# A change to a kernel

A Trainium2 kernel in raw Bass. Each change is traced through the code before it is run; then its result is given, and at the end why.

## The inputs

From the reference program:

~~~python
D_MODEL = 1024
BATCH = 1
SEQ = 256
DEPTH = 1
D_PLE = 256
RWKV_WIDTH = D_MODEL // 2
RWKV_HEAD = 64
RWKV_HEADS = RWKV_WIDTH // RWKV_HEAD
DECAY_LORA = 64
AAA_LORA = 64
GATE_LORA = 128
GN_EPS = RWKV_HEAD * 1e-5
DIFF_WIDTH = D_MODEL // 2
DIFF_HEADS = 4
DIFF_HEAD_DIM = DIFF_WIDTH // DIFF_HEADS // 2
SUBLN_EPS = 1e-5
Q_BLOCK = 128
D_FF = 4 * D_MODEL
NORM_EPS = 1e-6
RWKV_COLS = 3 * RWKV_WIDTH + DECAY_LORA + AAA_LORA + GATE_LORA
ATTN_COLS = 3 * DIFF_WIDTH
GATE_COLS = 2 * D_MODEL
IN_COLS = RWKV_COLS + ATTN_COLS + GATE_COLS
DEPTH_2 = 2
HEAD_DIM = 64
N_HEADS = D_MODEL // HEAD_DIM
D_MIX = N_HEADS * HEAD_DIM
H_A = N_HEADS // 2
H_B = N_HEADS - H_A
H_C = N_HEADS // 2
H_D = N_HEADS - H_C
D_FF_2 = 256 * ((8 * D_MODEL + 3 * 256 - 1) // (3 * 256))
FFN_RES_WEIGHT = 0.5
MOBA_BLOCK = 256
MOBA_TOPK = 3
MOBA_Q_BLOCK = 64
DILATED_BRANCHES = ((128, 1), (512, 4), (2048, 16))
ROPE_THETA = 10000.0
RMS_EPS = 1e-6
N_EVEN = (DEPTH_2 + 1) // 2
def setup_inputs(seed=0):
    out = dict(first_inputs(seed))
    for name, value in second_inputs(seed + 1).items():
        if name != "x":
            out[name + "_2"] = value
    return out
def setup_inputs(seed=0):
    import zlib
    import numpy as np
    out = dict(_drawn_inputs(seed))
    spreads = {}
    factors = {'rwkv_w2': 8.0,
     'rwkv_a0': 3.825,
     'rwkv_a2': 4.428,
     'rwkv_k_k': 7.146,
     'rwkv_k_a': 3.362,
     'rwkv_lnx_w': 3.559,
     'rwkv_lnx_b': 8.0,
     'lam_k1': 2.771,
     'lam_k2': 4.343,
     'norm_ple_g': 8.0,
     'norm_ffn1_2': 4.858,
     'norm_mix_2': 3.583,
     'g_q_b_2': 8.0,
     'g_k_b_2': 8.0,
     'b_f_2': 3.969,
     'g_q_c_2': 8.0,
     'g_k_c_2': 22.07,
     'g_q_d_2': 24.315,
     'g_k_d_2': 23.197,
     'norm_ffn2_2': 5.701}
    for name, (base, spread) in spreads.items():
        noise = np.random.default_rng([zlib.crc32(name.encode()), seed]).standard_normal(out[name].shape)
        drawn = base * np.exp(spread * noise) if base else spread * noise
        out[name] = jnp.asarray(drawn.astype(out[name].dtype))
    for name, factor in factors.items():
        out[name] = (out[name] * factor).astype(out[name].dtype)
    return out
~~~

## The kernel

This version passes the check below. Parts that the changes do not touch are left out, as marked.

~~~python
import math
from contextlib import ExitStack
import numpy as np
import concourse.bass as bass
from concourse import mybir
F = mybir.dt.float32
R = mybir.dt.float32r
ALU = mybir.AluOpType
ACT = mybir.ActivationFunctionType
AX = mybir.AxisListType
S = 256
D = 1024
# ... lines 13 to 36 left out
        per = PIECE // w
# ... lines 38 to 77 left out
    at, n = {}, 0
    for name, w in COLS:
        at[name] = n
# ... lines 81 to 87 left out
    at, n = {}, 0
    for name, w in CONSTS:
        at[name] = (n, w)
# ... lines 91 to 93 left out
    at, n = const_at()
# ... lines 95 to 101 left out
    same = t // 16 == n // 16
# ... lines 103 to 134 left out
    at, n = {}, 0
    for name, w in SMALL:
        at[name] = (n, w)
# ... lines 138 to 141 left out
        self.sem = sem
# ... lines 143 to 149 left out
        self.at = {}
# ... lines 151 to 162 left out
def program(nc, ws, xin, pin, colsin, constin, smallin, rowin, out):
# ... lines 164 to 167 left out
    with ExitStack() as ctx:
# ... lines 169 to 186 left out
        full = [sem(f"bank_full{i}") for i in range(8)]
        free = [sem(f"bank_free{i}") for i in range(8)]
# ... lines 189 to 201 left out
        rwkv_v = Named(sem("rwkv_dve"))
# ... lines 203 to 250 left out
        class Arena:
            def __init__(self, start=0):
                self.p = arena0 + start
            def __call__(self, shape, dt=F):
                size = 4 * int(np.prod(shape[1:]))
                names[0] += 1
                t = at(f"a{names[0]}", shape, dt, self.p)
                self.p += (size + 31) // 32 * 32
                assert self.p <= arena_end, (self.p - arena0, arena_end - arena0)
                return t
            def here(self):
                return self.p - arena0
        banks = [ctx.enter_context(nc.psum_tensor(f"ps{i}", [128, 512], F)) for i in range(8)]
        def K(name, rows=128):
# ... lines 265 to 275 left out
        ident = K("ident")
# ... lines 277 to 282 left out
        def b4(sl):
            return banks[sl.b][:, :].rearrange("p (u n) -> p u n", u=4)
        def b8(sl):
            return banks[sl.b][:, :].rearrange("p (u n) -> p u n", u=8)
        def first4(sl):
            return banks[sl.b][:, 0:256].rearrange("p (u n) -> p u n", u=4)
# ... lines 289 to 292 left out
        ar = Arena()
# ... lines 294 to 297 left out
        AR = ar([128, 4, 2, 2, 128])
        BT = ar([128, 4, 2, 128])
        KT = ar([128, 4, 2, 128])
# ... lines 301 to 319 left out
        YT = BT[:, :, :, :].rearrange("p c b n -> p c (b n)")
        BK0 = Arena(8 * 4 * S)([128, 2, 512])
        BKN = [[BK0[:, 0, :], BK0[:, 1, :]], [nt[0][:, :], nt[1][:, :]]]
        sw_ar, cum_ar, EP_ar, aa_ar, kk_ar, sq_ar = [Arena(keep + n * 16 * S) for n in range(6)]
        SS = [None] + [cum_ar([128, 4, 64]) for _ in range(3)]
        ub_ar = Arena(14 * 4 * S)
        far_ar = Arena(vend + 3 * 16 * S)
        def two(ar_):
# ... lines 328 to 333 stand in the diff
        oaL = Arena(vend + 4 * 16 * S)([128, 4, S], R)
        dar = Arena(vend)
        qT = dar([128, 4, S])
        kTt = dar([128, 4, S])
        vN = dar([128, 2, 512])
        obH = Arena(vend)([128, 4, S], R)
        obL = Arena(vend + 16 * S)([128, 4, S], R)
        gB = Arena(0)([128, 8, S])
# ... lines 342 to 349 left out
        gar = Arena(16 * 1024)
# ... lines 351 to 353 left out
        fa = Arena(0)
# ... lines 355 to 362 left out
        sgt = Arena(0)([128, 2, D])
        ga_ = Arena(0)
# ... lines 365 to 372 left out
        ta = Arena(0)
        amH = ta([128, 8, S], R)
        amL = ta([128, 8, S], R)
        Q = ta([128, 8, S])
        KK = ta([128, 8, S])
# ... lines 378 to 382 left out
        fg_rep = Arena(ta.here())([8, 128])
# ... lines 384 to 409 left out
        def emit(kind, **fields):
            for eng in [k for k in fields if k in due]:
                cur[0] = max(cur[0], due[eng]) + fields.pop(eng)
                due[eng] = cur[0]
                cur[0] += HANDOVER
            fields["kind"] = kind
            script.append(fields)
            return fields
        def take(scratch=False):
            b = idle_banks.pop(0)
            uses[b] += 1
            fills[b] += not scratch
            cur[0] = max(cur[0], bank_due[b])
            return Slot(b, uses[b], fills[b])
        def give(sl):
            idle_banks.append(sl.b)
            bank_due[sl.b] = cur[0]
# ... lines 427 to 429 left out
        def room(n):
            while len(idle_banks) < n:
                yield None
# ... lines 433 to 485 left out
        def cols_step(i, j, u, k, nk, src, slot, needs, wide=False):
# ... lines 487 to 531 left out
        def wide_piece(name, layer, c, needs, begin, evac):
# ... lines 533 to 535 left out
            sls = []
# ... lines 537 to 550 left out
        def wide_runs(name, layer, c, needs, begin, evac):
# ... lines 552 to 555 left out
            sls = [take(), take()]
# ... lines 557 to 566 left out
        runs = [0]
        def wide_two(jobs, needs):
            i0 = next_piece[0]
            sls = {}
# ... lines 571 to 598 left out
        def rows_mat(name, layer, kts, c, width, src, needs, evac, holds=False):
# ... lines 600 to 628 left out
        def rows_into_x(name, layer, kts, src, needs, evac, nm, have=None, turn=0):
# ... lines 630 to 722 left out
        class Norm:
# ... lines 724 to 784 left out
            def rows(self):
# ... lines 786 to 937 left out
        state = {}
# ... lines 939 to 972 left out
        def rwkv_keys():
# ... lines 974 to 984 left out
            for u, sl in enumerate(sums):
# ... lines 986 to 988 left out
            while "table" not in state:
# ... lines 990 to 1002 left out
            while "decays" not in state:
                yield None
            yield "dve"
            rwkv_v.mark("beta", "ab")
            emit("alpha_beta", dve=3.7)
            state["ab"] = cur[0]
# ... lines 1009 to 1013 left out
            rwkv_v.mark("rho", "fade", "rk")
            emit("rho", dve=2.7)
            yield from have(7)
            for q in range(2):
                yield "pe"
                yield from room(1)
                sl = take()
# ... lines 1021 to 1025 left out
            for u in range(2):
                yield "pe"
                yield from room(1)
                sl = take()
# ... lines 1030 to 1033 left out
            state["bonus"] = sl
            for blk in range(2):
                for n in range(2):
                    yield "pe"
                    yield from room(1)
                    sl = take()
                    emit("bk_turn", pe=0.37, n=n, blk=blk, slot=sl, bonus=state["bonus"])
                    yield "act"
# ... lines 1042 to 1047 stand in the diff
            if blk == 1:
                yield from have(7)
            at_ = {}
            def score(l, r, v, outs, over=None):
                yield "pe", state["ab"]
                yield from room(2)
                sls = [take(), take()]
                emit("score", pe=0.62, slots=sls, blk=blk, l=l, r=r, v=rwkv_v.at[v])
                yield "dve"
                emit("score_out", dve=0.65 * len(outs), slots=sls, blk=blk, outs=outs, over=over)
                for sl in sls:
                    give(sl)
                for dst, _ in outs:
                    at_[dst] = sls[1]
            def prods(*jobs, meet=None):
                sls = []
                at = 0.0
                if meet:
                    state["parts", meet, blk] = [part(l, r) for _, l, r, _, _ in jobs]
                for n, (dst, l, r, plus, over) in enumerate(jobs):
                    if meet and blk == 1:
                        while ("met", meet, n) not in state:
                            yield None
                        sl, at = state["met", meet, n]
                    elif meet:
                        while ("parts", meet, 1) not in state:
                            yield None
                        yield "pe"
                        yield from room(2)
                        sl, other = take(), take()
                        emit("prod", pe=1.09, slot=sl, parts=[(sl, *part(l, r)), (other, *state["parts", meet, 1][n])])
                        state["met", meet, n] = other, cur[0]
                    else:
                        yield "pe"
                        yield from room(1)
                        sl = take()
                        emit("prod", pe=1.09, slot=sl, parts=[(sl, *part(l, r))])
                    sls.append(sl)
                done = {}
                for sl, (dst, l, r, plus, over) in zip(sls, jobs):
                    if plus is None:
                        yield "act", at
                        emit("prod_out", act=0.52, slot=sl, blk=blk, dst=dst, over=done.get(over))
                    else:
                        yield "dve", at
                        emit("prod_add", dve=0.6, slot=sl, blk=blk, dst=dst, plus=plus, at_plus=at_.get(plus))
                    give(sl)
                    done[dst] = sl
                at_.update(done)
            def part(l, r):
                return blk, l, r, at_[l], at_[r]
            def with_eye(dst, src, over):
                yield "dve"
                emit("with_eye", dve=0.62, blk=blk, dst=dst, src=src, at=at_[src], over=at_[over], last=at_.get("eye", 0),
                     v=eye_v.add())
                at_["eye"] = eye_v.n
                at_[dst] = Slot(None, eye_v.n, None)
            yield from score("be", "al", "ab", [(0, "dgt")])
            yield from score("al", "be", "ab", [(1, "dgn"), (2, "ofn")])
            yield from with_eye(5, 0, 0)
            yield from prods((3, 0, 1, None, None), (4, 1, 0, None, None))
            if blk == 0:
                yield from prods((0, 3, 5, 5, None), (1, 4, 3, None, None), (5, 3, 4, None, 0), meet="U4")
                yield from prods((4, 1, 0, 0, None), (3, 5, 1, None, None), meet="U8")
            else:
                yield from with_eye(0, 3, 4)
                yield from prods((0, 0, 5, None, None), (1, 4, 3, None, None), (5, 3, 4, None, 0), meet="U4")
                yield from with_eye(4, 1, 5)
                yield from prods((4, 4, 0, None, None), (3, 5, 1, None, None), meet="U8")
            yield from prods((0, 3, 4, 4, None))
            yield from prods((1, 0, 2, None, None), (3, 2, 0, None, None), meet="M")
# ... lines 1119 to 1125 stand in the diff
            yield from room(1)
            sl = take()
            emit("own", pe=1.08, slot=sl, blk=blk, at=at_[2], vn=state["vn"])
# ... lines 1129 to 1135 stand in the diff
        def rwkv_chain():
            old = None
            for blk in range(2):
                while ("mats", blk) not in state:
                    yield None
                at_ = state["mats", blk]
                for q in range(2):
                    w = state["own", blk]
                    if old:
# ... lines 1145 to 1166 stand in the diff
                        yield from room(1)
                        sl = take()
                        emit("state", pe=1.13, slot=sl, blk=blk, q=q, u=w, bk=state["bk", blk])
                        yield "dve"
                        emit("state_out", dve=0.45 + 0.45 * (old is not None), slot=sl, n=2 * blk + q + 1)
                        give(sl)
                        state["s", 2 * blk + q + 1] = old = sl
                state["solved", blk] = w
        def rwkv_out(blk):
            while ("solved", blk) not in state:
                yield None
            at_ = state["mats", blk]
            yield "pe"
            yield from room(1)
            old = take()
            emit("y_old", pe=0.55 + 0.55 * blk, slot=old, blk=blk, s=state["s", 2 * blk + 1])
            yield "act"
            emit("y_old_out", act=0.5, slot=old, blk=blk)
            give(old)
            yield "pe"
            yield from room(2)
            sls = [take(), take()]
            emit("y", pe=1.14, slots=sls, blk=blk, u=[state["u", blk, q] for q in range(2)], rb=at_[3], rk=at_[4])
            yield "dve"
            emit("y_out", dve=0.73, slots=sls, blk=blk, old=old)
            for sl in sls:
# ... lines 1193 to 1195 left out
            emit("gn_sq", act=0.6, blk=blk, y=sls[1])
            yield "pe"
            yield from room(3)
            a, b, g = take(), take(), take()
# ... lines 1200 to 1299 left out
        def shifts():
            for n in range(len(RWKV_ORDER)):
                while len(to_shift) <= n:
# ... lines 1303 to 1311 left out
        def mixers_fill(nm):
            for p, c in enumerate(RWKV_ORDER):
                def shift(sl, c, nxt, p=p):
                    early.append((p, c, sl, cur[0]))
                    if p == 1:
                        nm.rows()
# ... lines 1318 to 1340 left out
                emit("ga", dve=0.7, slot=sl, n=(c - 3328) // 128)
                state["gA", (c - 3328) // 512] = sl
                if nxt:
                    emit_lo(nxt)
            for c in range(3328, 4352, 256):
                yield from cols_piece("w_in", 0, c, "h", nm.h_needs, ga)
            def gb(sl, c, nxt):
                emit("gb", dve=0.7, slot=sl, n=(c - 4352) // 128)
# ... lines 1349 to 1354 stand in the diff
            while "ob" not in state or "gates" not in state:
                yield None
            def pb(sl, c, nxt):
                emit("pb", dve=0.7, slot=sl, n=c // 128, sig=state["sig", "B", c // 512])
                if nxt:
                    emit_lo(nxt)
            for c in range(0, 1024, 512):
                if c:
                    yield "pe"
                    while "oa" not in state:
# ... lines 1365 to 1411 left out
        def swiglu(n, layer, nm, nxt_nm):
            at_ = {}
# ... lines 1414 to 1439 left out
            straight(rows_into_x(f"ffn{n}_w_down_2", layer, 22, "a", lambda k, b: (ff_v.sem, at_[k]), x_add(by_half),
# ... lines 1441 to 1659 left out
        def tensor_program(e):
            def claim(sl):
                if sl.n > 1:
                    e.wait_ge(free[sl.b], sl.n - 1)
            def read_out(sl):
                e.wait_ge(free[sl.b], sl.n)
            def half(n):
                return slice(64 * n, 64 * n + 64)
# ... lines 1668 to 1677 left out
            for s in script:
# ... lines 1679 to 1837 left out
                elif kind == "v_turn":
                    claim(sl)
                    e.wait_ge(c_ready.sem, 7)
                    for c in range(4):
                        t = e.transpose(banks[sl.b][:, 128 * c:128 * c + 128], vT[:, c, 128 * s["q"]:128 * s["q"] + 128], ident)
                    t.then_inc(full[sl.b], 1)
                elif kind == "bonus":
                    u = s["u"]
                    claim(sl)
                    e.wait_ge(rwkv_v.sem, rwkv_v.at["rk"])
# ... lines 1848 to 1851 left out
                elif kind == "bk_turn":
                    claim(sl)
                    read_out(s["bonus"])
                    e.wait_ge(rwkv_v.sem, rwkv_v.at["kap"])
                    src = (BT, KT)[s["n"]]
                    for c in range(4):
                        t = e.transpose(banks[sl.b][:, 128 * c:128 * c + 128], src[:, c, s["blk"], :], ident)
                    t.then_inc(full[sl.b], 1)
                elif kind == "score":
                    for z in s["slots"]:
                        claim(z)
                    e.wait_ge(rwkv_v.sem, s["v"])
                    side = {"al": AR[:, :, s["blk"], 0, :], "rh": AR[:, :, s["blk"], 1, :], "be": BT[:, :, s["blk"], :],
                            "ka": KT[:, :, s["blk"], :]}
                    l, r = side[s["l"]], side[s["r"]]
                    for i in range(4):
                        for g, q in ((0, 0), (1, 1), (0, 1), (1, 0)):
                            z = s["slots"][g]
                            t = e.matmul(banks[z.b][half(q), 64 * i:64 * i + 64], l[half(g), i, half(q)],
                                         r[half(g), i, half(q)], start=True, stop=True)
                            if i == 3 and (g, q) in ((0, 1), (1, 0)):
                                t.then_inc(full[z.b], 1)
                elif kind == "prod":
                    for z, _, _, _, at_l, at_r in s["parts"]:
                        claim(z)
# ... lines 1877 to 1881 left out
                    for h in range(8):
                        for n, (z, blk, l, r, _, _) in enumerate(s["parts"]):
                            for q in range(2):
                                t = e.matmul(banks[z.b][half(q ^ n), 64 * h:64 * h + 64], TB[blk][l][half(q), h, :],
                                             TB[blk][r][half(q), h, :], start=True, stop=True)
                            if h == 7:
                                t.then_inc(full[z.b], 1)
                elif kind == "own":
                    claim(sl)
                    read_out(s["at"])
                    read_out(s["vn"])
                    for h in range(8):
                        for q in range(2):
                            t = e.matmul(banks[sl.b][half(q), 64 * h:64 * h + 64], TB[s["blk"]][2][half(q), h, :],
                                         VN[half(q), s["blk"], head(h)], start=True, stop=True)
                    t.then_inc(full[sl.b], 1)
                elif kind == "from_state":
# ... lines 1899 to 1904 stand in the diff
                                         AR[half(g), i, s["blk"], 0, half(s["q"])], SS[s["n"]][half(g), i, :],
# ... lines 1906 to 1919 stand in the diff
                    read_out(s["bk"])
                    read_out(s["u"])
                    blk, rows = s["blk"], half(s["q"])
                    for i in range(4):
                        for g in range(2):
                            h = 4 * g + i
                            o = banks[sl.b][half(g), 64 * i:64 * i + 64]
                            e.matmul(o, BKN[blk][1][rows, head(h)], VN[rows, blk, head(h)], start=True, stop=False)
                            t = e.matmul(o, BKN[blk][0][rows, head(h)], TB[blk][1][rows, h, :], start=False, stop=True)
                    t.then_inc(full[sl.b], 1)
                elif kind == "y_old":
                    blk = s["blk"]
                    claim(sl)
                    read_out(s["s"])
                    for q in range(1 - blk, 2):
                        for i in range(4):
                            for g in range(2):
                                c = slice(128 * i + 64 * q, 128 * i + 64 * q + 64)
                                t = e.matmul(banks[sl.b][half(g), c], SS[2 * blk + q][half(g), i, :],
                                             AR[half(g), i, blk, 1, half(q)], start=True, stop=True)
                    t.then_inc(full[sl.b], 1)
                elif kind == "y":
                    blk = s["blk"]
                    for z in s["slots"]:
                        claim(z)
                    for x in s["u"] + [s["rb"], s["rk"]]:
                        read_out(x)
                    for i in range(4):
                        for g in range(2):
                            h = 4 * g + i
                            for q, z in enumerate(s["slots"]):
                                e.matmul(banks[z.b][half(g), 64 * i:64 * i + 64], VN[half(q), blk, head(h)],
                                         TB[blk][4][half(q), h, :], start=True, stop=False)
                            for q, z in enumerate(s["slots"]):
                                t = e.matmul(banks[z.b][half(g), 64 * i:64 * i + 64], TB[blk][1][half(q), h, :],
                                             TB[blk][3][half(q), h, :], start=False, stop=True)
                                if h == 7:
                                    t.then_inc(full[z.b], 1)
                elif kind == "gn_sum":
                    blk, a, b, g = s["blk"], s["a"], s["b"], s["g"]
                    tok = slice(128 * blk, 128 * blk + 128)
                    for x in (a, b, g):
                        claim(x)
# ... lines 1963 to 1969 left out
                elif kind == "d_soft":
                    h = s["h"]
                    for z in s["slots"]:
                        claim(z)
# ... lines 1974 to 2020 left out
                elif kind == "sb_z":
# ... lines 2022 to 2026 left out
                    for c0, k0, q0, q1 in ((0, 0, 0, 256), (256, 128, 128, 256)):
                        for p, z in enumerate(s["slots"]):
                            rows = slice(64 * p, 64 * p + 64)
                            t = e.matmul(banks[z.b][:, c0:c0 + q1 - q0], KK[rows, m, k0:k0 + 128], Q[rows, m, q0:q1],
# ... lines 2031 to 2033 left out
                elif kind == "sb_sum":
                    e.wait_ge(head_v.sem, s["v"])
                    for p, c in enumerate(s["slots"]):
                        claim(c)
                        o = banks[c.b]
                        parts = EH[s["m"] % 2][:, p, :], EL[s["i"]][:, p, :]
                        for n, E in enumerate(parts):
                            e.matmul(o[:, 0:256], ntri, E[:, 0:256], start=n == 0, stop=False)
                        for n, E in enumerate(parts):
                            e.matmul(o[:, 128:256], nones, E[:, 256:384], start=False, stop=n == 1)
                        for n, E in enumerate(parts):
                            t = e.matmul(o[:, 256:384], ntri, E[:, 256:384], start=n == 0, stop=n == 1)
                        t.then_inc(full[c.b], 1)
                elif kind == "soft":
                    m = s["m"]
                    for z in s["slots"]:
                        claim(z)
                    e.wait_ge(s["q_at"][0], s["q_at"][1])
                    e.wait_ge(s["k_at"][0], s["k_at"][1])
                    if s["fg"]:
                        e.wait_ge(fg_v.sem, s["fg"])
                        for p, z in enumerate(s["slots"]):
                            h, rows = 2 * m + p, slice(64 * p, 64 * p + 64)
                            e.matmul(banks[z.b][:, 0:384], bc(selr[rows, h:h + 1], 1, 128), fgb[rows, :], start=True,
                                     stop=False)
                    for q, (a0, a1) in enumerate(((0, 128), (128, 384))):
                        for p, z in enumerate(s["slots"]):
                            rows = slice(64 * p, 64 * p + 64)
                            t = e.matmul(banks[z.b][:, a0:a1], Q[rows, m, 128 * q:128 * q + 128], KK[rows, m, 0:a1 - a0],
# ... lines 2063 to 2065 left out
                elif kind == "soft_turn":
                    e.wait_ge(head_v.sem, s["w"])
                    for p, c in enumerate(s["slots"]):
                        claim(c)
                        for i in range(3):
                            t = e.transpose(banks[c.b][:, 128 * i:128 * i + 128], Eb[s["i"]][:, p, 128 * i:128 * i + 128],
                                            ident)
                        t.then_inc(full[c.b], 1)
                elif kind == "pv":
                    m = s["m"]
                    claim(sl)
                    e.wait_ge(s["et"][0], s["et"][1])
                    e.wait_ge(s["vv"][0], s["vv"][1])
                    for b, c0, q0 in ((0, 0, 0), (1, 256, 128)):
                        for p in range(2):
                            h = 2 * m + p
                            t = e.matmul(banks[sl.b][64 * p:64 * p + 64, q0:256], VV[:, b, 64 * h:64 * h + 64],
                                         ETb[s["i"]][:, p, c0:c0 + 256 - q0], start=b == 0, stop=b == 1)
                    t.then_inc(full[sl.b], 1)
        def scalar_program(e):
            own = [0]
            def ready(sl):
                e.wait_ge(full[sl.b], sl.f)
            def read_out(sl):
                e.wait_ge(free[sl.b], sl.n)
            def after_own():
                own[0] += 1
                e.wait_ge(act_own, own[0])
            e.dma_start(const[:, 0:256], constin[:, 0:256]).then_inc(ident_in, 16)
            e.dma_start(cols[:, :], colsin).then_inc(first_in, 16)
            for s in script:
                kind = s["kind"]
                sl = s.get("slot")
                if kind == "hi":
# ... lines 2100 to 2103 left out
                    n = slice(0 if j else PIECE // 2, PIECE)
                    e.copy(hi[j % NSPL][:, n], raw[j % NRAW][:, n]).then_inc(hi_ready, 1)
                elif kind == "first_hi":
                    n = slice(0, PIECE // 2)
                    e.wait_ge(first_raw, 16)
                    e.copy(hi[0][:, n], raw[0][:, n]).then_inc(first_hi, 1)
                elif kind == "n_part":
                    b, h = s["b"], s["h"]
                    read_out(sl)
                    e.copy(HH[:, 4 * h:4 * h + 4, 128 * b:128 * b + 128], n4[s["n"] % 2]).then_inc(h_hi.sem, 1)
# ... lines 2114 to 2130 left out
                elif kind == "f_stat":
                    b, h = s["b"], s["h"]
                    o = slice(512 * h, 512 * h + 512)
# ... lines 2134 to 2147 left out
                elif kind == "lora_out":
# ... lines 2149 to 2151 left out
                    for u in range(2):
                        o = slice(256 * u, 256 * u + 256)
# ... lines 2154 to 2189 left out
                elif kind == "v_out":
                    ready(sl)
                    e.copy(VN[:, s["q"], :], banks[sl.b][:, :]).then_inc(free[sl.b], 1)
                elif kind == "bk_out":
                    ready(sl)
                    e.copy(BKN[s["blk"]][s["n"]], banks[sl.b][:, :]).then_inc(free[sl.b], 1)
                elif kind == "prod_out":
                    if s["over"]:
                        read_out(s["over"])
                    ready(sl)
                    e.copy(TB[s["blk"]][s["dst"]][:, :, :], b8(sl)).then_inc(free[sl.b], 1)
# ... lines 2201 to 2210 stand in the diff
                    e.copy(YT[:, :, 128 * s["blk"] + first:128 * s["blk"] + 128],
                           b4(sl)[:, :, first:128]).then_inc(free[sl.b], 1)
                elif kind == "gn_sq":
                    blk = s["blk"]
                    read_out(s["y"])
                    e.activation(m2[blk], YT[:, :, 128 * blk:128 * blk + 128], ACT.Square).then_inc(rwkv_a.sem, 1)
                elif kind == "gn_mean":
                    blk = s["blk"]
                    ready(s["b"])
                    e.activation(m1[blk], b4(s["a"]), ACT.Copy, scale=1.0 / 64)
                    e.activation(m2[blk], b4(s["a"]), ACT.Square, scale=1.0 / 64).then_inc(free[s["a"].b], 1)
# ... lines 2222 to 2234 left out
                elif kind == "oa_hi":
                    read_out(s["gated"])
                    e.copy(oaH[:, :, 128 * s["blk"]:128 * s["blk"] + 128], m1[s["blk"]]).then_inc(rwkv_a.sem, 1)
# ... lines 2238 to 2246 left out
                elif kind == "d_turned":
                    ready(sl)
                    e.copy(ETs[:, :], banks[sl.b][:, 0:384]).then_inc(free[sl.b], 1)
# ... lines 2250 to 2258 left out
                elif kind == "d_hi":
                    e.wait_ge(diff_v.sem, s["v"])
                    e.copy(obH[:, s["h"], :], oT[:, :]).then_inc(diff_a.sem, 1)
# ... lines 2262 to 2271 left out
                elif kind == "pa":
                    n = s["n"]
                    e.wait_ge(merge_v.sem, s["v"])
                    e.copy(mH[:, n:n + 2, :], gA[:, n:n + 2, :]).then_inc(merge_a.sem, 1)
                elif kind == "half":
# ... lines 2277 to 2279 left out
                    e.copy(half_to[s["to"]][s["j"]][:, s["u"], :], b2(sl)[:, 1, :]).then_inc(half_a.sem, 1)
                elif kind == "relu":
                    n = s["n"]
                    e.wait_ge(ff_v.sem, s["v_r"])
                    e.copy(sH[:, n:n + 2, :], rl[(n // 2) % 2][:, :, :]).then_inc(ff_a.sem, 1)
                elif kind == "p_split":
                    e.wait_ge(p_in, 16)
                    e.copy(pH[:, :, :], pr[:, :, :]).then_inc(ple_a.sem, 1)
                elif kind == "ple":
                    ready(sl)
                    e.copy(plo[:, s["b"], 512 * s["h"]:512 * s["h"] + 512], banks[sl.b][:, :]).then_inc(free[sl.b], 1)
# ... lines 2291 to 2298 left out
                elif kind == "up":
                    m = s["m"]
                    e.wait_ge(ff_v.sem, s["v_u"])
                    e.copy(aH[:, m:m + 2, :], sgm[s["j"]][:, :, :]).then_inc(ff_a.sem, 1)
# ... lines 2303 to 2316 left out
                elif kind == "qn_out":
                    dst = (Q if s["qk"] == "Q" else KK)[:, s["n0"]:s["n0"] + 4, 128 * s["b"]:128 * s["b"] + 128]
                    ready(sl)
                    e.activation(dst, b4(sl), ACT.Copy, scale=s["scale"]).then_inc(free[sl.b], 1)
# ... lines 2321 to 2325 left out
                elif kind == "fg_w":
                    e.copy(selr[:, 0:8], K("sel"))
                    e.copy(wfh[:, :], SM("wf")).then_inc(fg_a.sem, 1)
# ... lines 2329 to 2336 left out
                elif kind == "sb_log":
                    E, ET = Eb[s["i"]], ETb[s["i"]]
                    for p, z in enumerate(s["slots"]):
                        ready(z)
                        e.copy(ET[:, p, :], banks[z.b][:, 0:384]).then_inc(free[z.b], 1)
# ... lines 2342 to 2348 left out
                elif kind == "sb_hi":
# ... lines 2350 to 2356 left out
                    e.copy(EH[s["m"] % 2][:, :, :], Eb[s["i"]][:, :, :]).then_inc(head_a.sem, 1)
# ... lines 2358 to 2370 left out
                elif kind == "turn_out":
                    for p, c in enumerate(s["slots"]):
                        ready(c)
                        e.copy(ETb[s["i"]][:, p, :], banks[c.b][:, 0:384]).then_inc(free[c.b], 1)
                elif kind == "o_hi":
                    ready(sl)
                    e.copy(amH[:, s["m"], :], banks[sl.b][:, 0:256]).then_inc(head_a.sem, 1)
        def vector_program(e):
            own = [0]
            def ready(sl):
                e.wait_ge(full[sl.b], sl.f)
            def read_out(sl):
                e.wait_ge(free[sl.b], sl.n)
            def after_own():
                own[0] += 1
                e.wait_ge(dve_own, own[0])
# ... lines 2387 to 2399 left out
            def add_halves(s, to):
                kind, j = s["kind"], s.get("j", s.get("n", 0) // 2 % 2)
                for u, x in enumerate((s["other"], s["slot"])):
                    e.wait_ge(half_a.sem, s["halves"][u])
                    e.tensor_tensor(to[:, u, :], b2(x)[:, 0, :], half_to[kind][j][:, u, :], ALU.add).then_inc(free[x.b], 1)
# ... lines 2405 to 2413 left out
            for s in script:
# ... lines 2415 to 2422 left out
                elif kind == "n_part":
# ... lines 2424 to 2430 left out
                    e.tensor_tensor(n4[n % 2], b4(sl), bc(g, 2, 128), ALU.mult).then_inc(free[sl.b], 1)
# ... lines 2432 to 2437 left out
                elif kind == "n_diag":
# ... lines 2439 to 2441 left out
                    e.tensor_scalar(dg[:, 1, :], ident, rstd[1], None, ALU.mult).then_inc(diag_ready.sem, 1)
# ... lines 2443 to 2453 left out
                    e.wait_ge(fin_a.sem, s["row"])
# ... lines 2455 to 2467 left out
                    e.wait_ge(factors.sem, s["at"])
# ... lines 2469 to 2512 left out
                elif kind == "alpha_beta":
                    e.wait_ge(rwkv_v.sem, rwkv_v.at["kk"])
                    e.wait_ge(rwkv_a.sem, rwkv_a.at["in"])
                    e.tensor_tensor(AR[:, :, :, 0, :], kk2, sw2, ALU.mult).then_inc(dve_own, 1)
# ... lines 2517 to 2528 left out
                elif kind == "rho":
                    e.wait_ge(c_ready.sem, 5)
                    e.wait_ge(rwkv_a.sem, max(rwkv_a.at["ep"], rwkv_a.at["emid"]))
                    e.tensor_tensor(AR[:, :, :, 1, :], r2, EP[:, :, :, :], ALU.mult).then_inc(rwkv_v.sem, 1)
# ... lines 2533 to 2545 left out
                elif kind == "score_out":
                    if s["over"]:
                        read_out(s["over"])
                    e.wait_ge(rwkv_v.sem, rwkv_v.at["ab"])
# ... lines 2550 to 2554 left out
                            t = e.tensor_tensor(TB[s["blk"]][dst][:, 4 * g:4 * g + 4, :], first4(z), bm(mask), ALU.mult)
                        t.then_inc(free[z.b], 1)
                    read_out(s["slots"][0])
                elif kind == "with_eye":
                    T = TB[s["blk"]]
# ... lines 2560 to 2563 left out
                    e.tensor_tensor(T[s["dst"]][:, :, :], T[s["src"]][:, :, :], bm("eye", 8),
                                    ALU.add).then_inc(eye_v.sem, 1)
                elif kind == "prod_add":
                    T = TB[s["blk"]]
# ... lines 2568 to 2576 left out
                    e.tensor_tensor(T[s["dst"]][:, :, :], b8(sl), plus, ALU.add).then_inc(free[sl.b], 1)
                elif kind == "from_out":
                    rows = slice(64 * s["q"], 64 * s["q"] + 64)
                    read_out(s["own"])
                    for g, z in enumerate(s["slots"]):
                        w = TB[s["blk"]][1][rows, 4 * g:4 * g + 4, :]
                        ready(z)
                        e.tensor_tensor(w, first4(z)[rows, :, :], w, ALU.add).then_inc(free[z.b], 1)
                    read_out(s["slots"][0])
                elif kind == "y_out":
                    blk = s["blk"]
                    read_out(s["old"])
                    for q, z in enumerate(s["slots"]):
# ... lines 2590 to 2592 left out
                        if 2 * blk + q == 0:
                            e.tensor_copy(y, first4(z)).then_inc(free[z.b], 1)
                        else:
                            e.tensor_tensor(y, first4(z), y, ALU.add).then_inc(free[z.b], 1)
# ... lines 2597 to 2622 left out
                elif kind == "gn_gate":
# ... lines 2624 to 2628 left out
                    e.tensor_tensor(m1[blk], m1[blk], b4(sl), ALU.mult).then_inc(free[sl.b], 1)
# ... lines 2630 to 2765 left out
                elif kind == "qk_a":
                    dst = (Q if s["qk"] == "Q" else KK)[:, s["n"]:s["n"] + 2, :]
                    ready(sl)
                    e.scalar_tensor_tensor(dst, b2(sl), s["scale"], RB2, ALU.mult, ALU.mult).then_inc(free[sl.b], 1)
# ... lines 2770 to 2817 left out
                elif kind == "fg_sum":
# ... lines 2819 to 2826 left out
                    e.tensor_copy(fg_rep[:, :].rearrange("p (o n) -> p o n", o=4),
                                  bc(K("ident", 8)[:, 0:32].rearrange("p (o n) -> p o n", o=1), 1, 4)).then_inc(fg_v.sem, 1)
                elif kind == "fg_out":
# ... lines 2830 to 2833 left out
                    for p in (32, 96):
                        rows = slice(p, p + 32)
                        low = fgb[rows, 128:384]
                        e.tensor_tensor(low, banks[sl.b][rows, 0:256], low.bitcast(F), ALU.subtract).then_inc(
# ... lines 2838 to 2884 left out
        def gpsimd_program(e):
            own = [0]
            def after_own(t):
                t.then_inc(pool_own, 1)
                own[0] += 1
                e.wait_ge(pool_own, own[0])
# ... lines 2891 to 2918 left out
                    e.wait_ge(fin_v.sem, s["sums"])
# ... lines 2920 to 2926 left out
        def sync_program(e):
# ... lines 2928 to 2939 left out
            for s in script:
# ... lines 2941 to 2965 left out
                elif kind == "store":
                    for n, (from_, v) in enumerate(s["x"]):
                        o = slice(512 * (n % 2), 512 * (n % 2) + 512)
                        e.wait_ge(from_, v)
# ... lines 2970 to 3005 left out
    for n, src in (("gq", "g_q_b_2"), ("gk", "g_k_b_2"), ("gqd", "g_q_d_2"), ("gkd", "g_k_d_2")):
# ... lines 3007 to 3032 left out
~~~

## The check

Each version is built for the chip and then run in the instruction-level simulator with its race detector on. The run must end, and the outputs must be finite and agree with the reference within bounds. A version can fail by a data race, a semaphore race, a deadlock, NaN or inf, wrong values, a read of memory that it has not written, or a refusal by the build. The simulator fills memory that was never written with NaN and refuses most reads of bytes that still belong to an earlier tile.

## Change 1, to the kernel above

~~~diff
--- before.py
+++ after.py
@@ -328,6 +328,9 @@
             return [ar_([128, 8, 64]) for _ in range(2)]
         TB = [two(far_ar) + two(far_ar) + two(aa_ar), two(ub_ar) + two(sw_ar) + two(kk_ar)]
         assert ub_ar.here() <= low
+        alpha_ar = Arena(0)
+        for blk in range(2):
+            TB[blk].append(alpha_ar([128, 8, 64]))
         m1 = [TB[blk][4][:, :, :].rearrange("p (c m) n -> p c (m n)", m=2) for blk in range(2)]
         m2 = [TB[blk][5][:, :, :].rearrange("p (c m) n -> p c (m n)", m=2) for blk in range(2)]
         oaH = Arena(vend + 3 * 16 * S)([128, 4, S], R)
@@ -1042,6 +1045,15 @@
                     emit("bk_out", act=0.56, n=n, blk=blk, slot=sl)
                     give(sl)
                     state["bk", blk] = sl
+            for blk in range(2):
+                yield "pe"
+                yield from room(1)
+                sl = take()
+                emit("al_turn", pe=0.37, blk=blk, slot=sl)
+                yield "act"
+                emit("al_out", act=0.56, blk=blk, slot=sl)
+                give(sl)
+                state["al", blk] = sl
         def rwkv_block(blk):
             while "ab" not in state:
                 yield None
@@ -1119,7 +1131,7 @@
             yield from prods((4, 1, 3, "eye", None))
             yield from prods((5, 1, 4, 4, None))
             last = at_[5]
-            while ("bk", 1) not in state:
+            while ("al", 1) not in state:
                 yield None
             yield from score("ka", "al", "kap", [(2, "over")])
             yield "pe"
@@ -1129,7 +1141,18 @@
             yield "act"
             emit("own_out", act=0.6, slot=sl, blk=blk)
             give(sl)
-            state["own", blk] = sl
+            at_[1], at_[6] = sl, state["al", blk]
+            yield from prods((2, 0, 1, None, None), (3, 0, 6, None, None), meet="T")
+            yield from prods((1, 5, 2, None, None), meet="U")
+            state["own", blk] = at_[1]
+            yield "pe"
+            yield from room(1)
+            sl = take()
+            emit("fold", pe=0.55, slot=sl, blk=blk, at=at_[3], at_5=at_[5])
+            yield "act"
+            emit("fold_out", act=0.56, slot=sl, blk=blk)
+            give(sl)
+            state["fold", blk] = sl
             yield from score("be", "rh", "rho", [(3, "incl")])
             yield from score("ka", "rh", "rho", [(4, "incl")], last)
             state["mats", blk] = at_
@@ -1145,22 +1168,13 @@
                         yield "pe"
                         yield from room(2)
                         sls = [take(), take()]
-                        emit("from_state", pe=0.65, slots=sls, blk=blk, q=q, n=2 * blk + q, old=old)
+                        emit("from_state", pe=0.65, slots=sls, blk=blk, q=q, n=2 * blk + q, old=old,
+                             fold=state["fold", blk])
                         yield "dve"
                         emit("from_out", dve=0.76, slots=sls, blk=blk, q=q, own=w)
                         for sl in sls:
                             give(sl)
                         w = sls[1]
-                    for k, (m, src, dst) in enumerate(((0, 1, 2), (5, 2, 1))):
-                        yield "pe"
-                        yield from room(1)
-                        sl = take()
-                        from_, to = q ^ (blk & k), q ^ (blk & 1 - k)
-                        emit("solve", pe=1.05, slot=sl, blk=blk, from_=from_, to=to, m=m, src=src, at_m=at_[m], at_src=w)
-                        yield "act"
-                        emit("solve_out", act=0.57, slot=sl, blk=blk, to=to, dst=dst)
-                        give(sl)
-                        w = sl
                     state["u", blk, q] = w
                     if (blk, q) != (1, 1):
                         yield "pe"
@@ -1349,6 +1363,9 @@
                 state["gB", (c - 4352) // 512] = sl
                 if nxt:
                     emit_lo(nxt)
+            yield "pe"
+            while ("fold", 1) not in state:
+                yield None
             for c in range(4352, 5376, 256):
                 yield from cols_piece("w_in", 0, c, "h", nm.h_needs, gb)
             yield "pe"
@@ -1899,6 +1916,7 @@
                     for z in s["slots"]:
                         claim(z)
                     read_out(s["old"])
+                    read_out(s["fold"])
                     for i in range(4):
                         for g, z in enumerate(s["slots"]):
                             t = e.matmul(banks[z.b][half(s["q"]), 64 * i:64 * i + 64],
@@ -1906,14 +1924,24 @@
                                          start=True, stop=True)
                             if i == 3:
                                 t.then_inc(full[z.b], 1)
-                elif kind == "solve":
+                elif kind == "al_turn":
                     claim(sl)
-                    read_out(s["at_m"])
-                    read_out(s["at_src"])
-                    m, src, rows = TB[s["blk"]][s["m"]], TB[s["blk"]][s["src"]], half(s["from_"])
-                    for h in range(8):
-                        t = e.matmul(banks[sl.b][half(s["to"]), 64 * h:64 * h + 64], m[rows, h, :], src[rows, h, :],
-                                     start=True, stop=True)
+                    e.wait_ge(rwkv_v.sem, rwkv_v.at["ab"])
+                    for c in range(4):
+                        t = e.transpose(banks[sl.b][:, 128 * c:128 * c + 128], AR[:, c, s["blk"], 0, :], ident)
+                    t.then_inc(full[sl.b], 1)
+                elif kind == "fold":
+                    blk = s["blk"]
+                    claim(sl)
+                    read_out(s["at"])
+                    read_out(s["at_5"])
+                    for i in range(4):
+                        for q in range(2):
+                            rows = half(q ^ blk)
+                            for g in range(2):
+                                o = slice(128 * i + 64 * q, 128 * i + 64 * q + 64)
+                                t = e.matmul(banks[sl.b][half(g), o], TB[blk][3][rows, 4 * g + i, :],
+                                             TB[blk][5][rows, 4 * g + i, :], start=True, stop=True)
                     t.then_inc(full[sl.b], 1)
                 elif kind == "state":
                     claim(sl)
@@ -2201,10 +2229,14 @@
                 elif kind == "own_out":
                     ready(sl)
                     e.copy(TB[s["blk"]][1][:, :, :], b8(sl)).then_inc(free[sl.b], 1)
-                elif kind == "solve_out":
-                    rows = slice(64 * s["to"], 64 * s["to"] + 64)
-                    ready(sl)
-                    e.copy(TB[s["blk"]][s["dst"]][rows, :, :], b8(sl)[rows, :, :]).then_inc(free[sl.b], 1)
+                elif kind == "al_out":
+                    e.wait_ge(rwkv_v.sem, rwkv_v.at["rk"])
+                    ready(sl)
+                    e.copy(TB[s["blk"]][6][:, :, :].rearrange("p (g i) d -> p g i d", g=2),
+                           banks[sl.b][:, :].rearrange("p (i g d) -> p g i d", g=2, d=64)).then_inc(free[sl.b], 1)
+                elif kind == "fold_out":
+                    ready(sl)
+                    e.copy(AR[:, :, s["blk"], 0, :], b4(sl)).then_inc(free[sl.b], 1)
                 elif kind == "y_old_out":
                     first = 64 * (1 - s["blk"])
                     ready(sl)
~~~

### Trace

1. The hunks, in order.
 - Layout: `alpha_ar = Arena(0)` appends `TB[0][6]` and `TB[1][6]`, each [128,8,64] fp32, 2048 bytes.
 - `rwkv_keys`: adds `al_turn` (PE) and `al_out` (ACT), one bank each per blk, and `state["al", blk]`.
 - `rwkv_block`: the wait becomes `("al", 1)`. After `own_out` come joint products T and U, then `fold` and `fold_out`.
 - `rwkv_chain`: `solve` and `solve_out` go; `from_state` gains `fold=`.
 - `mixers_fill`: `gb` is held until `("fold", 1)`.
 - PE: new `al_turn` and `fold` bodies, and a wait in `from_state`.
 - ACT: new `al_out` and `fold_out`; the latter writes `AR[:, :, blk, 0, :]`.

2. Space. The new tiles cover arena bytes 0 to 4096. `BK0` starts at 8*4*256 = 8192 and `ub_ar` at 14336, so neither is touched. `gB = Arena(0)([128, 8, S])` covers 0 to 8192 and does overlap. Could `gb` overwrite `TB[1][6]` too early? The last reader of `TB[.][6]` is product T, which precedes `fold` on PE. The `gb` pieces are emitted only after `("fold", 1)`, and the Trainium skill's TensorE page says matmuls start and complete in program order. Data arriving in a `gb` bank therefore implies T has finished reading. Closed.

3. Who used bytes 0 to 4096 before? The lines naming the first arena tiles are left out. `al_out` waits `rwkv_v.at["rk"]`, after the DVE reads in `rho`, and `ready(sl)`, which puts it behind `al_turn`. On PE that follows both `bonus` groups and every `bk_turn`. The printed lines show no later use of those bytes before `gB`.

4. `al_turn` values. `AR[:, c, blk, 0, :]` is [128 channels, 128 tokens]; the transposes give bank[token, 128c + 64g + d]. `al_out` reads `p (i g d) -> p g i d` and writes `p (g i) d`, so head 4g+i receives chunk i, half g. That is the `h = 4 * g + i` of `state`. The wait on "ab" covers the DVE write. The rearranged operands have three free dimensions. Right.

5. Product T: `(2, 0, 1)` and `(3, 0, 6)`. `part` takes `at_[0]`, `at_[1]` (the own slot, reassigned just before) and `at_[6]`, so all entries exist. Block 0 has n=0: rows half(q), output half(q). Block 1 has n=1: rows half(q), output half(1-q), so `TB[1][2]` and `TB[1][3]` come out with halves swapped. The old solve for blk=1, k=0 had from q, to q^1: the same swap. U multiplies `TB[1][5]` and `TB[1][2]`, both swapped, and outputs half(q^1), which restores straight order. The removed k=1 pass also read half(q^1) and wrote q. It agrees.

6. Overwrites. T's copies land on `TB[2]` (last read by `own`) and `TB[3]` (last read by the product `(4, 1, 3, "eye", None)`). Both readers are earlier on PE, and `prod_out` waits its own bank. U's copy lands on `TB[1]`, read by T, again earlier on PE. The next score's write to `TB[3]` follows a score issued after `fold`. No open hazard.

7. Algebra of `fold`. `TB[blk][3]` rows give (0ᵀα), [tokens, d]; the product with `TB[5]` gives [d, tokens], which is (5ᵀ0ᵀα)ᵀ. It lands in partitions half(g), columns 128i+64q, matching `AR[half(g), i, blk, 0, half(q)]` as `from_state` reads it. For blk=1, `rows = half(q ^ blk)` honours the swap. The value is the intended one.

8. `fold_out` overwrites alpha in `AR`. The readers are the `al` scores of that blk and `al_turn`, all before `fold` on PE. `from_state` waits `read_out(s["fold"])`. In `from_out`, `read_out(s["own"])` now names U's slot, whose `prod_out` increments `free`. With `old` None, `u` is that same slot, and `state` waits it. The removed `solve` waits guarded only `TB[0]`, `TB[5]`, `TB[1]` and `TB[2]` reads that moved into `prod`.

9. Liveness. T and U each take two banks per joint job, and block 0 waits for block 1's parts, as "M" does; block 1's progress to its T parts does not need block 0's T. `gb` waits on `fold`, and none of the printed lines leading to `fold` needs `gb`. No cycle shows.

10. PE tile placement in `fold`. One bank `sl.b` takes all 16 matmuls. For i=0, blk=0:
 - q=0, g=0: rows 0–63, output partitions 0–63, columns 0–63.
 - q=0, g=1: rows 0–63, output partitions 64–127, columns 0–63.
 - q=1, g=0: rows 64–127, output partitions 0–63, columns 64–127.
 - q=1, g=1: rows 64–127, output partitions 64–127, columns 64–127.
 The next i returns to rows 0–63, the last trip ends on columns 448–511, and blk=1 only swaps the row order. So row tile 0 and row tile 64 both write quadrants 0–1 of one bank, and likewise quadrants 2–3, with no wait between them.

11. Does anything close that? The columns are disjoint, but the Trainium skill's PSUM page says different row tiles may not access one bank at the same time, that software must synchronise them, and that two TensorE writes from different row tiles of one tiling mode into one bank and quadrant raise a collision at four or more fp32 columns. Here each writes 64. Issue order does not separate them, since matmuls on different row groups run concurrently.

12. Neighbours for comparison. `score` uses rows half(g) into bank `slots[g]`; `from_state` does the same; `y` uses rows half(q) into `slots[q]`. `prod` and `own` give each row half its own output half. `y_old` pairs half(g) with half(g). `state` and the removed `solve` used a single row half. `fold` is the one printed group where both row halves meet in the same bank and quadrant.

13. Weighing. Data flow, halves, overlays and waits come out consistent. The one fault found is in `fold`: two PE row tiles write the same PSUM bank and quadrants unsynchronised, on every schedule and for both blocks. The forecast is a PSUM bank conflict, with some doubt over whether the check sees it.

Verdict before the run: it fails with a data race (chance of passing: 30 in 100).

### Result

The version failed with a data race.

~~~text
PsumBankConflict: PSUM bank conflict (core 0): PE WRITE(ps3) and the earlier PE WRITE(ps3) both use PSUM bank 3, partitions 0-31, and nothing orders them: the earlier instruction is PE instruction #1426 and engine PE is only synchronized with PE instructions through #1360. PSUM collision: two Tensor Engine matmuls from different row tiles (stationary operands at SBUF partitions 0 and 64, tiling mode 64x64) write the same PSUM bank quadrant (partitions 0-63 and 0-63) without ordering. The PE array runs different row tiles of one tiling mode concurrently; on trn2 this is NRT error 1004 (PSUM_COLLISION) at 4 or more fp32 columns per matmul and silently wrong sums at 1-2 columns.
Prior Instruction I-7552 :  PE Matmult wait:S[bank_free7]>=11 out=[dt.float32@ps3_set:[[512, 64], [1, 64]]] in=[dt.float32@a24_90_set:[[512, 64], [1, 64]], dt.float32@a22_88_set:[[512, 64], [1, 64]]] start_tensor_calc=True stop_tensor_calc=True tile_size=(64, 64) tile_position=(0, 0) 
Current Instruction I-7554 :  PE Matmult out=[dt.float32@ps3_set+64:[[512, 64], [1, 64]]] in=[dt.float32@a24_90_set+32768:[[512, 64], [1, 64]], dt.float32@a22_88_set+32768:[[512, 64], [1, 64]]] start_tensor_calc=True stop_tensor_calc=True tile_size=(64, 64) tile_position=(64, 0) 
~~~

## Trying a fix

Step 10 found this fault. The message shows it on `ps3`: I-7552 at `tile_position=(0, 0)` is block 0's q=0, g=0 write, and I-7554 at `(64, 0)`, output `ps3_set+64`, is q=1, g=0. PE is synchronized only through #1360, while the earlier write is #1426.

~~~diff
--- before.py
+++ after.py
@@ -1147,11 +1147,12 @@
             state["own", blk] = at_[1]
             yield "pe"
-            yield from room(1)
-            sl = take()
-            emit("fold", pe=0.55, slot=sl, blk=blk, at=at_[3], at_5=at_[5])
+            yield from room(2)
+            sls = [take(), take()]
+            emit("fold", pe=0.55, slots=sls, blk=blk, at=at_[3], at_5=at_[5])
             yield "act"
-            emit("fold_out", act=0.56, slot=sl, blk=blk)
-            give(sl)
-            state["fold", blk] = sl
+            emit("fold_out", act=0.8, slots=sls, blk=blk)
+            for sl in sls:
+                give(sl)
+            state["fold", blk] = sls
             yield from score("be", "rh", "rho", [(3, "incl")])
             yield from score("ka", "rh", "rho", [(4, "incl")], last)
@@ -1917,5 +1918,6 @@
                         claim(z)
                     read_out(s["old"])
-                    read_out(s["fold"])
+                    for z in s["fold"]:
+                        read_out(z)
                     for i in range(4):
                         for g, z in enumerate(s["slots"]):
@@ -1933,15 +1935,16 @@
                 elif kind == "fold":
                     blk = s["blk"]
-                    claim(sl)
+                    for z in s["slots"]:
+                        claim(z)
                     read_out(s["at"])
                     read_out(s["at_5"])
                     for i in range(4):
-                        for q in range(2):
+                        for q, z in enumerate(s["slots"]):
                             rows = half(q ^ blk)
                             for g in range(2):
-                                o = slice(128 * i + 64 * q, 128 * i + 64 * q + 64)
-                                t = e.matmul(banks[sl.b][half(g), o], TB[blk][3][rows, 4 * g + i, :],
+                                t = e.matmul(banks[z.b][half(g), 64 * i:64 * i + 64], TB[blk][3][rows, 4 * g + i, :],
                                              TB[blk][5][rows, 4 * g + i, :], start=True, stop=True)
-                    t.then_inc(full[sl.b], 1)
+                            if i == 3:
+                                t.then_inc(full[z.b], 1)
                 elif kind == "state":
                     claim(sl)
@@ -2236,6 +2239,7 @@
                            banks[sl.b][:, :].rearrange("p (i g d) -> p g i d", g=2, d=64)).then_inc(free[sl.b], 1)
                 elif kind == "fold_out":
-                    ready(sl)
-                    e.copy(AR[:, :, s["blk"], 0, :], b4(sl)).then_inc(free[sl.b], 1)
+                    for q, z in enumerate(s["slots"]):
+                        ready(z)
+                        e.copy(AR[:, :, s["blk"], 0, 64 * q:64 * q + 64], first4(z)).then_inc(free[z.b], 1)
                 elif kind == "y_old_out":
                     first = 64 * (1 - s["blk"])
~~~

Each `fold` bank now receives one row tile, for both blocks, and each of its four 64-column blocks is written once over all 128 partitions. `fold_out` reads exactly those 256 columns and puts token half q back in place. `from_state` waits for both copies. The new demand is two banks, which `score` and the joint products already ask for; the altered bank order, or a fault after the old stopping point, remains the risk. A pass is likely. Chance of passing: 82 in 100.

The patched version passed the check.

The pass confirms that two slots remove the conflict in both blocks and show no second fault; the patched version was not run on a chip. The patch cures the fault: each bank now receives one row tile, and the two row tiles need no wait between them. It gives up one more bank per `fold` and splits the alpha copy in two. By the code, `from_state`'s q=1 reads take the token half that the second copy writes.

## Why change 1 failed

The rule is in the Trainium skill's PSUM page: different PE row tiles of one tiling mode may not access one bank and quadrant unsynchronised, disjoint columns or not, and software must keep them apart. Before the change, each `solve` read one row half, `half(s["from_"])`, and took a bank of its own.

A run of the failing version on the chip would be expected to end in an error: the skill page measures error 1004 at four or more fp32 columns per matmul, and each here has 64. The chip case is not run.

The trace in hindsight. The forecast was right. Steps 10 to 12 decided it and hold: the expansion of (i, q, g), the rule, and the contrast with `score`, `from_state` and `y`. The doubt in step 13 whether the check sees the conflict is settled: it does. The patched version keeps the layout, products, alpha overwrite and `gb` hold of steps 2 to 9, so the check found no fault there. Step 3 rested on left-out lines for the earlier users of bytes 0 to 4096, and step 9 on the printed lines only.

To carry over. When a change adds matmuls that use different row tiles, here the two 64-partition halves of their operands, list row tile, output partitions and bank for each; two row tiles of one tiling mode that write the same bank and quadrant need an ordering between them, or separate banks or quadrants, even with disjoint columns.
